# A change to a kernel

A Trainium2 kernel in raw Bass. Each change is traced through the code before it is run; then its result is given, and at the end why.

## The inputs

From the reference program:

~~~python
D_MODEL = 1024
BATCH = 1
SEQ = 512
DEPTH = 1
HEAD_DIM = 64
ROPE_THETA = 10000.0
RMS_EPS = 1e-6
NEG_INF = -1e30
Q_BLOCK = 64
A_HEADS = 8
IDX_HEADS = 8
IDX_DIM = 32
DSA_TOPK_MAX = 256
B_HEADS = 8
B_KV_HEADS = 2
B_GROUP = B_HEADS // B_KV_HEADS
CMP_LEN = 32
CMP_STRIDE = 16
CMP_HIDDEN = 128
SLC_LEN = 64
SLC_TOPN = 16
WINDOW = 512
N_GROUPS = 4
EXPERTS_PER_GROUP = 8
N_EXPERTS = N_GROUPS * EXPERTS_PER_GROUP
TOP_K_INNER = 2
D_EXPERT = 256
MOE_BLOCK = 256
IN_SPLITS = (A_HEADS * HEAD_DIM, HEAD_DIM, HEAD_DIM, IDX_HEADS * IDX_DIM, IDX_DIM, IDX_HEADS,
             B_HEADS * HEAD_DIM, 6 * B_KV_HEADS * HEAD_DIM, 3 * B_HEADS, D_MODEL, D_MODEL)
IN_WIDTH = sum(IN_SPLITS)
SPLIT_POINTS = tuple(int(v) for v in np.cumsum(IN_SPLITS)[:-1])
N_HEADS = 8
QK_NOPE_DIM = 128
QK_ROPE_DIM = 64
V_HEAD_DIM = 128
Q_LORA_RANK = 3 * D_MODEL // 8
KV_LORA_RANK = D_MODEL // 4
Q_BLOCK_2 = 128
CONV_CHANNELS = D_MODEL
CONV_WIDTH = 31
D_FF = 4 * D_MODEL
N_BRANCHES = 2
def setup_inputs(seed=0):
    out = dict(first_inputs(seed))
    for name, value in second_inputs(seed + 1).items():
        if name != "x":
            out[name + "_2"] = value
    for name, value in third_inputs(seed + 2).items():
        if name != "x":
            out[name + "_3"] = value
    return out
def setup_inputs(seed=0):
    import zlib
    import numpy as np
    out = dict(_drawn_inputs(seed))
    spreads = {}
    factors = {'b_group': 8.0, 'fox_bf_3': 4.84}
    for name, (base, spread) in spreads.items():
        noise = np.random.default_rng([zlib.crc32(name.encode()), seed]).standard_normal(out[name].shape)
        drawn = base * np.exp(spread * noise) if base else spread * noise
        out[name] = jnp.asarray(drawn.astype(out[name].dtype))
    for name, factor in factors.items():
        out[name] = (out[name] * factor).astype(out[name].dtype)
    return out
~~~

## The kernel

This version passes the check below. Parts that the changes do not touch are left out, as marked.

~~~python
from collections import deque
from contextlib import ExitStack
import numpy as np
import concourse.bass as bass
from concourse import mybir
ALU = mybir.AluOpType
ACT = mybir.ActivationFunctionType
F32 = mybir.dt.float32
F32R = mybir.dt.float32r
U32 = mybir.dt.uint32
I32 = mybir.dt.int32
AX = mybir.AxisListType.X
P = 128
# ... lines 14 to 73 left out
class Signal:
    def __init__(self, sem):
        self.sem, self.n, self.at = sem, 0, {}
    def __call__(self, key):
        return self.sem, self.at.get(key, 0)
# ... lines 79 to 87 left out
class Lane:
    def __init__(self, engine, own, ends, name):
        self.go, self.own, self.ends, self.name = engine, own, ends, name
        self.passed, self.last, self.tile = {}, None, 0
    def wait_ge(self, sem, val):
        if val and self.passed.get(sem, 0) < val:
            self.passed[sem] = val
            self.go.wait_ge(sem, val)
    def inc(self, signal, key=None, by=1):
        signal.n += by
        if key is not None:
            assert signal.at.get(key, signal.n) == signal.n, key
            signal.at[key] = signal.n
        self.last = (signal.sem, signal.n)
        return signal.sem, by
    def end(self, stage):
        self.ends[stage, self.name] = self.last
    def ended(self, stage, name):
        return self.ends.get((stage, name)) or (self.own.sem, 0)
class Slab:
    def __init__(self, slot, pieces, before):
        self.slot, self.pieces, self.before, self.freed, self.also = slot, pieces, before, None, []
# ... lines 110 to 114 left out
def build(nc, a, out):
    with ExitStack() as ctx:
# ... lines 117 to 139 left out
        tm = [sb(f"t{i}", [P, 512]) for i in range(8)]
        sm = [sb(f"m{i}", [P, 8]) for i in range(24)]
# ... lines 142 to 162 left out
        mm, tp = signal("s_mm"), signal("s_tp")
        ev, hi, own_a = signal("s_ev"), signal("s_hi"), signal("s_act")
        dv, lo, own_v = signal("s_dv"), signal("s_lo"), signal("s_dve")
        pl = signal("s_pl")
# ... lines 167 to 180 left out
        ident, ones = C("ident"), C("ones")
        sw64, sw32 = C("swap64"), C("swap32")
        def vcol(name, k):
            return vec[:, VCOL[name] + k:VCOL[name] + k + 1]
# ... lines 185 to 209 left out
        def stream(slot, w, cols, K=8, ring=(0, 1, 2)):
            s, v = columns(slot, w, cols, K)
            first = len(tiles)
# ... lines 213 to 265 left out
        def turns(e, items, key):
# ... lines 267 to 269 left out
            i.then_inc(*e.inc(tp, key))
# ... lines 271 to 278 left out
            e.go.tensor_tensor(N.acc[:], N.acc[:], N.square(k)[:], ALU.add).then_inc(*e.inc(dv, (N.tag, "add", k)))
# ... lines 280 to 282 left out
        def act_root(e, N):
            e.wait_ge(*mm((N.tag, "sum")))
            e.wait_ge(*dv("eps"))
            e.go.activation(N.root, N.bank[:, 0:NT], ACT.Sqrt, bias=eps, scale=1.0 / N.n).then_inc(*e.inc(ev, (N.tag, "root")))
# ... lines 287 to 301 left out
        def dve_diagonal(e, N):
# ... lines 303 to 308 left out
            e.go.tensor_reduce(N.root, four(N.acc[:]), AX, ALU.add).then_inc(*e.inc(dv, (N.tag, "sum")))
        def act_root_of(e, N):
            e.wait_ge(*dv((N.tag, "sum")))
            e.go.activation(N.root, N.root, ACT.Sqrt, bias=eps, scale=1.0 / N.n).then_inc(*e.inc(ev, (N.tag, "root")))
# ... lines 313 to 392 left out
        first = [(sA[m // 2], wA[m // 2], P * (m % 2), P, None, "rope", qa[:, m, :]) for m in range(4)]
# ... lines 394 to 442 left out
        def p1_act(e):
# ... lines 444 to 453 left out
            for g in range(NG):
# ... lines 455 to 466 left out
                elif kind in ("rope", "both"):
                    f = -0.125 if g < 4 or kind == "both" else 1.0
                    r = nth[g]
                    e.go.activation(dst, b[:], ACT.Copy, scale=f).then_inc(*e.inc(own_a))
# ... lines 471 to 549 left out
        def p1_pe(e):
# ... lines 551 to 560 left out
            for g in range(NG):
                s, w, c, n, i, _, _ = first[g]
# ... lines 563 to 622 left out
        class Turns:
# ... lines 624 to 641 left out
            def take(self, e, key, dst, src):
                e.wait_ge(*tp(key))
# ... lines 644 to 816 left out
        def att1_act(e):
            e.tile_end = gate_t[15]
            e.wait_ge(*dv(("roped", len(turned_) - 1)))
            for t in range(LAST):
                if t < NU:
# ... lines 822 to 825 left out
                    e.wait_ge(*tp(("t", t - 4, 1 if t >= 4 and units1[t - 4][0] == "c" else 0)))
                    if kind == "c":
                        e.go.activation(sv_of(t), sv_of(t), ACT.Exp, scale=-1.0).then_inc(*e.inc(ev, ("exp", t)))
# ... lines 829 to 848 left out
        def att1_dve(e):
            e.tile_end = gate_t[15]
            side = side0 = sel = None
            for t in range(LAST):
                if t < NU:
# ... lines 854 to 857 left out
                    if kind == "c":
                        e.wait_ge(*tp(("t", t - 4, 0)))
# ... lines 860 to 904 left out
                if 0 <= t - 1 < NU and units1[t - 1][0] == "c":
# ... lines 906 to 909 left out
                    e.go.tensor_reduce(S[:, 0:8], sv, AX, ALU.add).then_inc(*e.inc(dv, ("sum", 4 * i)))
# ... lines 911 to 917 left out
                if t in fin_at:
# ... lines 919 to 930 left out
                    if br in (0, 3) and i >= 2:
                        e.wait_ge(*tp(("turn", i - 2, br == 3)))
# ... lines 933 to 940 left out
        class Merge:
            def __init__(self, tag, gate, gcol, yw, src, high, low, done, free, dst, add, rot, bias=None, lead=0):
# ... lines 943 to 946 left out
                for c in range(2):
                    held.append((columns(next(rot), gate, [(gcol + 512 * c, 512)]), columns(next(rot), yw, [(512 * c, 512)])))
                self.order = [("gate", m) for m in range(lead)]
                for m in range(8):
                    self.order += [("gate", m + lead)] if m + lead < 8 else []
                    self.order.append(("wy", m))
                for what, m in self.order:
# ... lines 954 to 956 left out
                    mine.append(len(tiles) - 1)
                    if m % 4 == 3:
                        slabs[sw_].freed = (lo, ("lo", mine[-1]))
        def merge_pe(e, M, src, then=None, banks=None, begun=0):
            for what, m in M.order:
                if what == "gate":
                    if m >= 3:
                        e.wait_ge(*ev((M.tag, "sig", m - 3)))
                    elif banks is not None:
# ... lines 966 to 971 left out
                elif banks is not None:
# ... lines 973 to 976 left out
        def merge_act(e, M, ready=None, then=None):
            for n, (what, m) in enumerate(M.order):
# ... lines 979 to 993 left out
                elif then is not None:
                    then(m)
        def merge_dve(e, M, then=None, between=None):
            for n, (what, m) in enumerate(M.order):
# ... lines 998 to 1012 left out
                if M.bias:
                    i = e.go.scalar_tensor_tensor(out=d, in0=b, scalar=vcol(M.bias, m), in1=g, op0=ALU.add, op1=ALU.mult)
# ... lines 1015 to 1034 left out
        def rotate(*slots_):
            while True:
# ... lines 1037 to 1039 left out
        for j, (c, w_) in enumerate(((0, "w_br_a"), (0, "w_br_b"), (1, "w_br_a"), (1, "w_br_b"))):
            yE_s.append(columns(4 + j, a[w_], [(512 * c, 512)], 4))
            if j >= 2:
                slabs[yE_s[-1][0]].also.append((dv, ("fin", 15)))
        for j in range(16):
# ... lines 1045 to 1047 left out
            yE_t.append(len(tiles) - 1)
# ... lines 1049 to 1055 left out
        def mixE_act(e):
            e.tile_end = E_END - 1
            act_hi(e, yE_t[1])
            for w_ in range(2):
                e.wait_ge(*tp(("turn", NT - 1, w_ == 0)))
# ... lines 1061 to 1087 left out
        def grown(e, k):
            e.go.activation(h[:, k, :], x[:, k, :], ACT.Copy, scale=vcol("norm_ffn", k)).then_inc(*e.inc(ev, ("h2", k)))
        def mixE_dve(e):
            e.tile_end = E_END - 1
            for w_ in range(2):
                e.wait_ge(*tp(("turn", NT - 1, w_ == 1)))
# ... lines 1094 to 1103 left out
            for m in range(8):
# ... lines 1105 to 1107 left out
                e.go.tensor_scalar(lw[:, m, :], lw[:, m, :], vcol("norm_ffn", m), None, ALU.mult).then_inc(*e.inc(dv, ("lw", m)))
# ... lines 1109 to 1153 left out
        c4 = [room(4) for _ in range(8)]
# ... lines 1155 to 1164 left out
        rowb = [room(1024) for _ in range(2)]
        xg = [room(1024) for _ in range(2)]
        xgT = [room(8, P) for _ in range(2)]
# ... lines 1168 to 1170 left out
        assert room.top <= 9216, room.top
# ... lines 1172 to 1195 left out
        def route_pe(e):
# ... lines 1197 to 1210 left out
            products_at(e, [(ps[7][:, i:i + 1], n2.acc[:, P * i:P * i + P], ones[:, 0:1]) for i in range(NT)], ("n2", "sum"))
# ... lines 1212 to 1216 left out
            def spread_columns(bank, v, key):
                items = []
                for i in range(NT):
                    c = v[:, i:i + 1]
                    items.append((bank[:, P * i:P * i + P], bass.AP(tensor=c.tensor, offset=c.offset, ap=[c.ap[0], [0, P]]), ident))
# ... lines 1222 to 1228 left out
        def route_act(e):
            e.wait_ge(*mm("logits"))
            e.go.activation(lgT[0:36, :], ps[6][0:36, :], ACT.Copy).then_inc(*e.inc(ev, "lgT"))
            e.wait_ge(*mm(("n2", "sum")))
            e.wait_ge(*dv("eps"))
            e.go.activation(r2, ps[7][:, 0:4], ACT.Sqrt, bias=eps, scale=1.0 / D).then_inc(*e.inc(ev, ("n2", "root")))
            grown(e, 7)
            e.wait_ge(*dv(("n2", "recip")))
            for i in range(NT):
                for c in range(2):
                    e.wait_ge(*tp(("row", i, c)))
                    e.go.activation(rowb[i][:, 512 * c:512 * c + 512], ps[row_nth[i, c] % 4][:], ACT.Copy, scale=r2[:, i:i + 1]
# ... lines 1241 to 1254 left out
        def route_dve(e):
# ... lines 1256 to 1264 left out
            e.wait_ge(*tp("lg"))
# ... lines 1266 to 1355 left out
        def gather(e, bb):
            s = (in_xg if bb < NMAIN else in_xh)[bb % 2]
            e.wait_ge(*tp(("x", bb - 2, 1)))
# ... lines 1359 to 1366 left out
        moe_w = [[None, None] for _ in range(2 * NB)]
# ... lines 1368 to 1378 left out
        slabs[moe_w[4][0][0]].also += [(tp, ("row", NT - 1, 1))]
        M1 = len(slabs)
        def more_sp(e):
            for h_ in range(2 * NMAIN, 2 * NB):
# ... lines 1383 to 1385 left out
                for j, _ in moe_w[h_]:
# ... lines 1387 to 1452 left out
        def moe_act(e, b0, b1):
            def turned_x(bb):
                for c in range(2):
                    e.wait_ge(*tp(("x", bb, c)))
# ... lines 1457 to 1465 left out
            for bb in range(b0, b1):
# ... lines 1467 to 1469 left out
                e.wait_ge(*tp(("g", bb)))
# ... lines 1471 to 1537 left out
        def if_more(e, v, body, mine, last=None):
# ... lines 1539 to 1562 left out
        def back_act(e):
            def square(n, k0, k1):
                for k in range(k0, k1):
                    e.go.activation(squares[n][:, k, :], x[:, k, :], ACT.Square, scale=(1.0, vcol("norm_final", k))[n]
# ... lines 1567 to 1570 left out
            for k in range(8):
                e.wait_ge(*dv(("xm", NMAIN - 1, k)))
                e.go.activation(hpV[0][:, k, :], x[:, k, :], ACT.Copy, scale=gain34[:, k:k + 1]).then_inc(*e.inc(ev, ("hpV", k)))
# ... lines 1574 to 1581 left out
            e.wait_ge(*mm(("n4", "sum")))
            e.go.activation(roots[1], n4.bank[:, 0:NT], ACT.Copy, scale=1.0 / D).then_inc(*e.inc(ev, "mean4"))
# ... lines 1584 to 1586 left out
        def back_dve(e):
# ... lines 1588 to 1595 left out
            e.conv = e.inputs = 0
# ... lines 1597 to 1610 left out
            e.go.memset(ureg[:, :, 0:30], 0.0).then_inc(*e.inc(dv, "pad2"))
# ... lines 1612 to 1624 left out
        cv, oT = room(8, 512), room(8, 512)
        room.top += 4096
        hb2 = [[room(512) for _ in range(4)] for _ in range(2)]
        cq, ckv = room(3, 512), room(2, 512)
        room.top = ARENA - 2 * 542 - 248
        cw, ureg = room(8, 31), room(2, 542)
        kr = [tabs[:, 2, :], at("krB", 30 * KB, [P, 512])]
        dg = [tabs[:, 3, P * j:P * j + P] for j in range(2)]
# ... lines 1633 to 1642 left out
        def head_weights(j):
            v = slots[8 + j][:, 0:2304].rearrange("p (k n) -> p k n", k=3)
            pieces = []
            for k in range(3):
                src = a["w_uq_2"][P * k:P * k + P, 768 * j:768 * j + 768].rearrange("p (h d) -> p h d", h=4)
                pieces.append((v[:, k, 0:512].rearrange("p (h d) -> p h d", h=4), src[:, :, 0:128]))
                pieces.append((v[:, k, 512:768].rearrange("p (h d) -> p h d", h=4), src[:, :, 128:192]))
            uq.append((slab(8 + j, pieces), v))
# ... lines 1651 to 1657 left out
        for t in fill_t[6:]:
            low_on_pool.add(t)
            slabs[tiles[t][0]].freed = (pl, ("lo", t))
        K1 = len(slabs)
        for s in range(K0, K1):
            if slabs[s].before is None:
                slabs[s].also.append(MOE_END)
# ... lines 1665 to 1671 left out
        def filled(j):
            return (dv if j % 2 else ev)(("fill", j))
        def p2_sp(e):
            e.wait_ge(*MOE_END[0](MOE_END[1]))
            e.go.dma_start(cw, a["conv2T"]).then_inc(*e.inc(in_cw, "cw", 16))
        def p2_pe(e):
# ... lines 1678 to 1719 left out
            for j in range(2, P2_FILL):
                e.wait_ge(*dv(("p2", j)))
                pe_tile(e, fill_t[j], ps[j][:], hpN, (lambda k: pl(("hpN", k))) if j == 2 else None)
# ... lines 1723 to 1750 left out
        def fill_act(e, j):
            if j % 2 == 0:
                e.wait_ge(*mm(("tile", fill_t[j])))
                e.wait_ge(*dv(("fill", j - 1)))
                if j == 0:
                    e.wait_ge(*dv(("scaled", 0)))
                e.go.activation(sig_of(j)[:], fill_bank(j)[:], ACT.Tanh, scale=0.5).then_inc(*e.inc(ev, ("fill", j)))
            act_hi(e, fill_t[j] + 2)
        def fill_dve(e, j):
            m = j // 2
            if j < 2:
                e.wait_ge(*mm(("tile", fill_t[j])))
# ... lines 1763 to 1786 stand in the diff
                        e.go.tensor_scalar(cw, cw, 0.5, None, ALU.mult).then_inc(*e.inc(dv, "cw"))
# ... lines 1788 to 1805 stand in the diff
                                          op1=ALU.mult).then_inc(*e.inc(dv, (tag, k)))
        def p2_pool(e):
            for k in range(8):
                e.wait_ge(*ev(("hpN", k)))
                e.go.tensor_tensor(hpN[1][:, k, :], hpn_u(k)[:], hpN[0][:, k, :].bitcast(F32), ALU.subtract).then_inc(*e.inc(pl, ("hpN", k)))
        def p2_dve(e):
            def take(g):
                e.wait_ge(*mm(("tile", qk_t[g])))
                e.go.tensor_tensor(qk_dst[g], ps[g][:], r34[:], ALU.mult).then_inc(*e.inc(dv, ("p2", g)))
            def norm(k0, k1):
                for k in range(k0, k1):
                    e.wait_ge(*pl(("hpN", k - 2)))
# ... lines 1818 to 1845 left out
            e.go.tensor_tensor(tm[7][:], tm[7][:], cos64, ALU.mult).then_inc(*e.inc(own_v))
            e.wait_ge(*e.last)
            for h_ in range(2):
                e.go.tensor_tensor(half(kr[h_], 64 * h_), half(tm[7], 64 * h_), half(ps[4], 64 * h_), ALU.add
                                   ).then_inc(*e.inc(dv, "kr" if h_ else None))
            e.wait_ge(*dv("pad2"))
            e.wait_ge(*ev("r3row"))
            for j in range(P2_FILL):
                fill_dve(e, j)
# ... lines 1855 to 1861 stand in the diff
        MIDWAY, ENDING = {1: "kn", 0: "vv"}, {3: "qr", 2: "qn"}
        fill_end = [FILL2 * (j + 1) // (16 - P2_FILL) for j in range(16 - P2_FILL)]
        def dealt(t):
            for j, end in enumerate(fill_end):
                if t < end:
                    first = fill_end[j - 1] if j else 0
                    return 24 * j + 24 * max(t + 1 - first, 0) // (end - first)
# ... lines 1869 to 1874 stand in the diff
                if r == 0:
                    e.wait_ge(*(pl if fill_t[j] in low_on_pool else lo)(("lo", fill_t[j])))
                    if j > P2_FILL:
                        e.wait_ge(*filled(j - 1))
                p, k, w_ = pair_of(fill_t[j]), r // 3, r % 3
                i = e.go.matmul(ps[5][:], p[w_ // 2][:, k, :], hpN[w_ % 2][:, k, :], start=r == 0, stop=r == 23)
                if r == 23:
                    i.then_inc(*e.inc(mm, ("tile", fill_t[j])))
                e.fill += 1
        def roped_pair(hh):
            return hb2[hh // 2 % 2][1]
        def head2_pe(e, hh, part):
# ... lines 1887 to 1894 left out
            elif part == "qn":
# ... lines 1896 to 1898 left out
            elif part == "kn":
# ... lines 1900 to 1909 left out
        def head2_act(e, hh, part):
# ... lines 1911 to 1915 left out
            if part == "qr":
                e.wait_ge(*mm(("s2", 4 * (hh - 3) + 3)))
                e.go.activation(roped_pair(hh), ps[3][:], ACT.Copy, scale=-SC2).then_inc(*e.inc(own_a))
                e.wait_ge(*(dv(("qr", hh - 2)) if hh else dv("kr")))
                for q in range(4):
                    to, of = 32 * q, 32 * (q ^ 1)
                    e.go.activation(tm[7][to:to + 32, :], ps[3][of:of + 32, :], ACT.Copy, scale=-SC2 if q % 2 else SC2
                                    ).then_inc(*e.inc(ev if q == 3 else own_a, ("qr", hh) if q == 3 else None))
            elif part == "qn":
                e.wait_ge(*mm(("s2", last)))
                e.go.activation(qn, ps[3][:], ACT.Copy, scale=-SC2).then_inc(*e.inc(ev, ("qn", hh)))
            elif part == "kn":
# ... lines 1928 to 1939 left out
        def att2_pe(e):
            e.fill = 0
# ... lines 1942 to 1952 left out
            for t in range(STEPS2):
                middle = (dealt(t - 1) + dealt(t) + 1) // 2
                ahead = units2[t][0] + 1 if t < NU2 and units2[t][0] < 7 else None
                if t < NU2:
                    hh, i = units2[t]
# ... lines 1958 to 1965 left out
                if ahead is not None and units2[t][1] in MIDWAY:
                    head2_pe(e, ahead, MIDWAY[units2[t][1]])
                fill_pe(e, middle)
                if t == NU2 + 1:
                    e.wait_ge(*ev(("e2", NU2 - 2)))
                    pe_tile(e, mN[0].tiles[0], ps[0][:], hpN)
                if 0 <= t - 2 < NU2:
                    i, s = units2[t - 2][1], tm[(t - 2) % 4]
                    b = turns2.bank(("t2", t - 2))
                    turns2.wait(e, ("t2", t - 2))
# ... lines 1976 to 1982 stand in the diff
                    vv, p = hb2[hh % 2][3], tm[4 + (t - 3) % 2]
                    e.wait_ge(*turns2.taken(("t2", t - 3)))
                    e.wait_ge(*ev(("vv", hh)))
                    e.wait_ge(*ev(("oT", hh - 1)))
                    products(e, ps[4][:, P * i:P * i + P], [(vv[:, P * j:P * j + P], p[:, P * j:P * j + P]) for j in range(i + 1)],
                             ("o2", t - 3))
                fill_pe(e, dealt(t))
                if ahead is not None and units2[t][1] in ENDING:
                    head2_pe(e, ahead, ENDING[units2[t][1]])
        def att2_act(e):
            for part in ("qr", "qn", "kn", "vv"):
                head2_act(e, 0, part)
            for t in range(STEPS2):
                ahead = units2[t][0] + 1 if t < NU2 and units2[t][0] < 7 else None
                if t < NU2:
                    hh, i = units2[t]
                    s, m, n = tm[t % 4], sm[t % 12], P * (i + 1)
                    e.wait_ge(*dv(("mx2", t, "two")))
                    e.wait_ge(*tp(("t2", t - 4)))
                    e.go.activation(s[:, 0:n], ps[t % 2][:, 0:n], ACT.Exp, bias=m[:, 0:1], scale=-1.0, accum_out=m[:, 2:3]
                                    ).then_inc(*e.inc(ev, ("e2", t)))
                if 0 <= t - 2 < NU2:
                    i, p = units2[t - 2][1], tm[4 + (t - 2) % 2]
                    e.wait_ge(*mm(("o2", t - 4)))
                    e.wait_ge(*dv(("x3", 7)))
                    turns2.take(e, ("t2", t - 2), p[:, 0:P * (i + 1)], turns2.bank(("t2", t - 2))[:, 0:P * (i + 1)])
                if 0 <= t - 3 < NU2 and units2[t - 3][1] == 0:
                    hh = units2[t - 3][0]
                    e.wait_ge(*mm(("o2", t - 3)))
                    e.go.activation(oT[:, hh, :], ps[4][:], ACT.Copy).then_inc(*e.inc(ev, ("oT", hh)))
                if ahead is not None and units2[t][1] in MIDWAY:
                    head2_act(e, ahead, MIDWAY[units2[t][1]])
                for j in fills_at(t):
# ... lines 2016 to 2021 stand in the diff
                if t == NU2 + 1:
                    act_hi(e, mN[0].tiles[1])
# ... lines 2024 to 2038 stand in the diff
                e.go.scalar_tensor_tensor(out=x[:, k, :], in0=x[:, k, :], scalar=vcol("norm_final", k), in1=r3row[:],
                                          op0=ALU.mult, op1=ALU.mult).then_inc(*e.inc(dv, ("x3", k)))
            for t in range(STEPS2):
                if 0 <= t - 1 < NU2:
                    m = sm[(t - 1) % 12]
                    e.wait_ge(*ev(("e2", t - 1)))
                    e.go.reciprocal(m[:, 3:4], m[:, 2:3]).then_inc(*e.inc(dv, ("rc2", t - 1)))
                if t < NU2:
                    hh, i = units2[t]
                    b, m, n = ps[t % 2], sm[t % 12], P * (i + 1)
                    e.wait_ge(*mm(("s2", t)))
                    e.go.tensor_tensor_reduce(out=b[:, 0:n], in0=b[:, 0:n], in1=cm(i), scale=1.0, scalar=3e38, op0=ALU.add,
                                              op1=ALU.min, accum_out=m[:, 0:1]).then_inc(*e.inc(dv, ("mx2", t, "two")))
                if t < NU2 and units2[t][1] == 2 and units2[t][0] < 7 and units2[t][0] % 2:
                    head2_dve(e, units2[t][0] + 1)
# ... lines 2054 to 2058 left out
                conv_dve(e, CONV2)
                for j in fills_at(t):
                    fill_dve(e, j)
        n_ln = Norm("nln", 8, D, tm[4], tm[5:7], roots[0], ps[7])
        def ln_pe(e, m):
            if m == 3:
                e.wait_ge(*dv(("qr", 7)))
                e.wait_ge(*pl(("cvadd", 7)))
                products(e, ps[6][:], [(ones, tm[7][:])], "cvsum")
            if m == 5:
                e.wait_ge(*ev(("vv", 7)))
                pe_sum(e, n_ln)
            if m == 6:
                pe_spread(e, n_ln)
# ... lines 2073 to 2079 stand in the diff
        def ln_act(e, m):
            if m == 4:
                for k in range(8):
                    e.wait_ge(*dv(("cv0", k)))
                    act_square(e, n_ln, k, cv[:, k, :])
            if m == 5:
                act_root(e, n_ln)
            if m == 7:
                for k in range(8):
                    e.wait_ge(*dv(("cvn", k)))
                    e.go.activation(cv[:, k, :], cv[:, k, :], ACT.Silu, bias=vcol("conv_ln_b_2", k)).then_inc(*e.inc(ev, ("cvs", k)))
        def last_taps(e, n):
            conv_dve(e, 8 if n < 8 else len(taps2))
        def ln_dve(e, m):
            if m == 4:
                e.wait_ge(*mm("cvsum"))
                e.wait_ge(*tp(("t2", NU2 - 1)))
                e.go.tensor_scalar(tm[3][:], ps[6][:], 1.0 / D, None, ALU.mult).then_inc(*e.inc(own_v))
                e.wait_ge(*e.last)
                for k in range(8):
                    e.go.tensor_tensor(cv[:, k, :], cv[:, k, :], tm[3][:], ALU.subtract).then_inc(*e.inc(dv, ("cv0", k)))
# ... lines 2101 to 2105 left out
            if m == 6:
                dve_row(e, n_ln)
                scaled(e, n_ln, cv, cv, "conv_ln_g_2", "cvn")
        merged2 = at("merged2", 144 * KB, [P, 8, 512])
        mo = oT
# ... lines 2111 to 2114 left out
        mN = [Merge("mNa", w2, 2752, a["w_o_attn_2"], oT, hiN, at("oT_lo", 96 * KB, [P, 8, 512], F32R), lambda k: ev(("oT", k)),
                    [(mm, ("o2", NU2 - 1))], merged2, False, rot, lead=2)]
        mN.append(Merge("mNb", w2, 3776, a["w_pw2_2"], cv, hiN, at("cv_lo", 80 * KB, [P, 8, 512], F32R), lambda k: ev(("cvs", k)),
                        [(mm, ("tile", mN[0].wy[7]))], merged2, True, rot, "b_pw2_2", lead=1))
        oN = [t for c in range(2) for t in stream(next(rot), a["w_out_2"], [(512 * c, 512)])]
        slabs[N_FIRST].also.append((mm, ("qn", 7)))
        slabs[N_FIRST + 1].also += [(mm, ("s2", NU2 - 1)), (mm, ("qn", 7)), (pl, ("lo", fill_t[15]))]
# ... lines 2122 to 2124 left out
        def mixN_act(e):
# ... lines 2126 to 2136 left out
            for m in range(8):
                e.wait_ge(*pl(("x6", m)))
                e.go.activation(hpN[0][:, m, :], x[:, m, :], ACT.Copy, scale=vcol("norm_mlp_pre_2", m)).then_inc(*e.inc(ev, ("hpF", m)))
            act_root_of(e, n7)
        def add_norm(e, N, src, gain, tag, then):
            dve_recip(e, N)
            dve_row(e, N)
            for k in range(8):
                e.go.scalar_tensor_tensor(out=src[:, k, :], in0=src[:, k, :], scalar=vcol(gain, k), in1=N.bank[:], op0=ALU.mult,
# ... lines 2146 to 2150 left out
        def add_pool(e, src, tag):
            for k in range(8):
                e.wait_ge(*dv((tag, "part", k)))
                e.go.tensor_tensor(x[:, k, :], x[:, k, :], src[:, k, :], ALU.add).then_inc(*e.inc(pl, (tag, k)))
        def norm_split_dve(e, N, gain, hp, tag, bufs, then=None):
# ... lines 2156 to 2159 left out
            for k in range(8):
                e.wait_ge(*dv((tag, k - len(bufs))))
                e.go.scalar_tensor_tensor(out=bufs[k % len(bufs)][:], in0=x[:, k, :], scalar=vcol(gain, k), in1=N.bank[:], op0=ALU.mult,
# ... lines 2163 to 2174 left out
        def mixN_dve(e):
# ... lines 2176 to 2183 left out
            def low(k):
                e.wait_ge(*ev(("hpF", k)))
                e.go.scalar_tensor_tensor(out=hpN[1][:, k, :], in0=x[:, k, :], scalar=vcol("norm_mlp_pre_2", k),
# ... lines 2187 to 2190 left out
        def mixN_pe(e):
            banks = [ev(("e2", NU2 - 2)), ev(("e2", NU2 - 1)), turns2.taken(("t2", NU2 - 1)), ev(("vv", 7)), ev(("oT", 7)), filled(15)]
# ... lines 2193 to 2209 left out
        yF = cv
# ... lines 2211 to 2222 left out
        def ffn_pe(e):
            def first_k(k):
                e.wait_ge(*pl(("x6", k)))
# ... lines 2226 to 2251 left out
        def ffn_act(e):
# ... lines 2253 to 2281 left out
            for k in range(8):
                e.wait_ge(*pl(("x8", k)))
                e.go.activation(hpU[0][:, k, :], x[:, k, :], ACT.Copy, scale=vcol("norm_g_3", k)).then_inc(*e.inc(ev, ("hpU", k)))
            act_root_of(e, n9)
        def ffn_dve(e):
# ... lines 2287 to 2320 left out
            def lowU(k):
                e.wait_ge(*ev(("hpU", k)))
                e.go.scalar_tensor_tensor(out=hpU[1][:, k, :], in0=x[:, k, :], scalar=vcol("norm_g_3", k),
# ... lines 2324 to 2338 left out
        raws = [room(515) for _ in range(2)]
        ig, aM, Am = (room(512) for _ in range(3))
# ... lines 2341 to 2350 left out
        for hh in range(4):
            ml_t.append(stream(next(rot), w3, [(256 * hh, 256), (1024 + 256 * hh, 256)])
# ... lines 2353 to 2358 left out
        for hh in range(8):
            fox_t.append(stream(next(rot), w3, [(5128 + 1024 * q + P * hh, P) for q in range(4)]))
        SP_ = len(slabs)
        m3.append(Merge("m3b", w3, 12304, a["w_branch_3"][1], y3, hi3, lo3, lambda k: dv(("take", ("F", "ot", 4 * k + 3))),
                        [(mm, ("F", "o", 31)), (dv, ("take", ("F", "ot", 31)))], merged3, True, rot, lead=1))
        for g in range(4):
            pool_t.append(stream(next(rot), w3, [(9232 + 256 * g, 256), (10256 + 256 * g, 256)]))
        m3.append(Merge("m3c", w3, 13328, a["w_branch_3"][2], y3, hi3, lo3, lambda k: dv(("yP", k)),
# ... lines 2367 to 2374 left out
        def gates_pe(e):
# ... lines 2376 to 2387 left out
            for k in range(8):
                e.wait_ge(*pl(("x8", k)))
# ... lines 2390 to 2398 left out
        def gates_act(e):
            e_ = tm[1]
            def tap0(q):
                e.wait_ge(*dv(("M", "ev", q, 0)))
                e.go.activation(hb3[1][:, q, :], raws[q % 2][:, 0:512], ACT.Copy, scale=conv3[:, channel(0, q), 0:1]
# ... lines 2404 to 2415 left out
            e.go.activation(e_[0:12, :], e_[0:12, :], ACT.Exp, scale=-1.0).then_inc(*e.inc(own_a))
# ... lines 2417 to 2426 left out
            e.go.activation(ig[0:4, :], ig[0:4, :], ACT.Exp, scale=-1.0).then_inc(*e.inc(ev, "floor"))
# ... lines 2428 to 2432 left out
            for q in range(4):
                b = hb3[1][:, q, :]
                e.wait_ge(*dv(("M", "cv", 0, q)))
# ... lines 2436 to 2438 left out
        def conv3_dve(e, hh, q):
            r, o, ch = raws[q % 2], hb3[(hh + 1) % 2][:, q, :], channel(hh, q)
            e.wait_ge(*ev(("M", "tap0", q, hh)))
            for k in range(1, 4):
                if k > 1:
                    e.wait_ge(*e.last)
                e.go.scalar_tensor_tensor(out=o, in0=r[:, k:k + 512], scalar=conv3[:, ch, k:k + 1], in1=o, op0=ALU.mult,
                                          op1=ALU.add).then_inc(*e.inc(dv if k == 3 else own_v, ("M", "cv", hh, q) if k == 3 else None))
        def take0(e, q):
            e.wait_ge(*mm(("tile", ml_t[0][q])))
            dst = tm[7][:]
            if q < 4:
                e.wait_ge(*dv(("M", "cv", 0, q - 2)))
                dst = raws[q % 2][:, 3:515]
            e.go.tensor_tensor(dst, SM.bank(q, 0)[:], r9[:], ALU.mult).then_inc(*e.inc(dv, ("M", "ev", q, 0)))
        def gates_pool(e):
            for k in range(8):
                e.wait_ge(*ev(("hp3", k)))
                e.go.tensor_tensor(hp3[1][:, k, :], tm[4 + k % 3][:], hp3[0][:, k, :].bitcast(F32), ALU.subtract
                                   ).then_inc(*e.inc(pl, ("hp3", k)))
        def gates_dve(e):
# ... lines 2460 to 2463 left out
            def norm(k0, k1):
                for k in range(k0, k1):
                    e.wait_ge(*pl(("hp3", k - 3)))
                    g.scalar_tensor_tensor(out=tm[4 + k % 3][:], in0=x[:, k, :], scalar=vcol("norm_g_3", k), in1=r9[:], op0=ALU.mult,
# ... lines 2468 to 2501 left out
            e.wait_ge(*tp(("M", "v0", 0)))
# ... lines 2503 to 2507 left out
        def gates_dve2(e):
            e.wait_ge(*tp("cols"))
            e.go.tensor_copy(cols3.rearrange("p a b -> p (a b)"), ps[0][:, 0:32]).then_inc(*e.inc(dv, "cols"))
        def spread(rows, n, r):
            idc = ident[0:n, r:r + 1]
# ... lines 2513 to 2525 left out
        class Stage3:
            def __init__(self, tag, plan, n, units, lag):
                self.tag, self.units, self.lag = tag, units, lag
                keys, self.nth, self.evicted = [], {}, []
                for t in range(-1, n):
                    if 0 <= t - 2 < units:
                        keys.append((tag, "t", t - 2))
                    if 0 <= t - lag < units:
                        keys.append((tag, "ot", t - lag))
                    for q, hh in plan[t]:
                        if q in ("v0", "v1", "v"):
                            keys.append((tag, q, hh))
                        else:
                            self.nth[q, hh] = len(self.evicted)
                            self.evicted.append((tag, "ev", q, hh))
# ... lines 2541 to 2571 left out
        def ml_pe(e):
# ... lines 2573 to 2576 left out
            for t in range(-1, NM):
# ... lines 2578 to 2604 left out
                for q, hh in plan_m[t]:
# ... lines 2606 to 2618 left out
                    else:
# ... lines 2620 to 2622 left out
                        if q == 0 and hh < 2:
                            arrived = row9 if hh == 0 else lambda k: pl(("hp3", k))
# ... lines 2625 to 2628 left out
        def ml_take(e, key, mine):
# ... lines 2630 to 2637 left out
            elif key[1] == "ot":
# ... lines 2639 to 2644 left out
        def ml_act(e):
            def exp(t):
                if 0 <= t < 16:
# ... lines 2648 to 2650 left out
                    e.go.activation(w[:, 0:n], w[:, 0:n], ACT.Exp, bias=cols3[:, i, hh:hh + 1], scale=-1.0).then_inc(*e.inc(ev, ("M", "e", t)))
            def silu(hh, m):
                b = hb3[(hh + 1) % 2][:, m, :]
                e.wait_ge(*dv(("M", "cv", hh, m)))
                e.go.activation(b, b, ACT.Silu).then_inc(*e.inc(ev, ("M", "silu", hh, m)))
            for t in range(-1, NM):
                if 0 <= t - 2 < 16:
                    ml_take(e, ("M", "t", t - 2), False)
                if 0 <= t - 3 < 16:
                    m = sm[(t - 3) % 12]
# ... lines 2661 to 2663 left out
                if 0 <= t - 4 < 16:
                    m = sm[(t - 4) % 12]
# ... lines 2666 to 2669 left out
                for q, hh in plan_m[t]:
# ... lines 2671 to 2683 left out
                    if q < 4:
                        r, o, ch = raws[q % 2], hb3[(hh + 1) % 2][:, q, :], channel(hh, q)
                        e.wait_ge(*dv(("M", "cv", hh, q - 2) if q >= 2 else ("M", "cv", hh - 1, q + 2)))
# ... lines 2687 to 2689 left out
                        e.go.activation(o, r[:, 0:512], ACT.Copy, scale=conv3[:, ch, 0:1]).then_inc(*e.inc(ev, ("M", "tap0", q, hh)))
                    else:
                        e.wait_ge(*tp(("M", "v0", hh) if q == 5 else ("M", "v1", hh - 1)))
# ... lines 2693 to 2698 left out
        def ml_dve(e):
            def wt(t):
                if 0 <= t < 16:
# ... lines 2702 to 2705 left out
                    e.wait_ge(*tp(("M", "t", t - 3)))
                    e.go.tensor_tensor(tm[t % 3][:, 0:n], hb3[(hh + 1) % 2][:, 6, 0:n], cm(i), ALU.add).then_inc(*e.inc(dv, ("M", "wt", t)))
            for t in range(-1, NM):
                if 0 <= t < 16:
                    hh, i = unit3[t]
                    n, w, m = P * (i + 1), tm[t % 3], sm[t % 12]
# ... lines 2712 to 2723 left out
                if 0 <= t - 3 < 16:
                    m = sm[(t - 3) % 12]
                    e.wait_ge(*mm(("M", "o", t - 3)))
                    e.wait_ge(*dv(("M", "rc", t - 3)))
                    e.wait_ge(*tp(("M", "ot", t - 7)))
                    e.go.tensor_scalar(oM(t - 3), ps[4 + (t - 3) % 2][:, 0:256], m[:, 3:4], None, ALU.mult
                                       ).then_inc(*e.inc(dv, ("M", "o", t - 3)))
                if 0 <= t - 4 < 16:
                    m = sm[(t - 4) % 12]
                    e.wait_ge(*ev(("M", "sq", t - 4)))
                    e.go.tensor_scalar(m[:, 5:6], m[:, 4:5], 1.0 / 256, 1e-6, ALU.mult, ALU.add).then_inc(*e.inc(dv, ("M", "ms", t - 4)))
                if 0 <= t - 5 < 16:
                    m = sm[(t - 5) % 12]
# ... lines 2737 to 2742 left out
                for q, hh in plan_m[t]:
                    if q in ("v0", "v1"):
                        ml_take(e, ("M", q, hh), True)
                    elif q == "row":
                        if hh == 0:
                            gates_dve2(e)
                    elif hh:
# ... lines 2750 to 2763 left out
        def gz_act(e):
            for j, t in enumerate(gz_t):
# ... lines 2766 to 2769 left out
                if j == 3:
                    e.go.activation(pick[:], ident[:, 4:12], ACT.Copy).then_inc(*e.inc(own_a))
                    e.go.activation(Bc_hi[:], Bc, ACT.Copy).then_inc(*e.inc(ev, "Bc"))
        def gz_dve(e):
# ... lines 2774 to 2776 left out
            for j, t in enumerate(gz_t):
# ... lines 2778 to 2780 left out
                if j % 4 < 2:
                    i = e.go.scalar_tensor_tensor(out=y3[:, k, :], in0=y3[:, k, :], scalar=vcol("ml_norm_g_3", k), in1=tm[j % 3][:],
# ... lines 2783 to 2792 left out
        fb = [room(4, 512) for _ in range(2)]
        fg = [room(512) for _ in range(3)]
# ... lines 2795 to 2850 left out
        def fox_take(e, key, mine):
# ... lines 2852 to 2859 left out
            elif key[1] == "ot":
                hh, i = unit3[key[2]]
                e.wait_ge(*tp(key))
# ... lines 2863 to 2869 left out
        def fox_act(e):
            for t in range(-1, NF):
                if 0 <= t < 32:
                    hh, i = unit3[t]
                    w, m, n = tm[t % 4], sm[t % 12], P * (i + 1)
                    e.wait_ge(*dv(("F", "mx", t)))
                    e.go.activation(w[:, 0:n], w[:, 0:n], ACT.Exp, bias=m[:, 0:1], scale=-1.0, accum_out=m[:, 2:3]).then_inc(*e.inc(ev, ("F", "e", t)))
                if 0 <= t - 2 < 32:
                    fox_take(e, ("F", "t", t - 2), False)
                for q, hh in plan_f[t]:
# ... lines 2880 to 2891 left out
                    if q == 0:
                        i_ = e.go.activation(buf[:, 0, :], b[:], ACT.Copy, scale=-128 ** -0.5)
                    elif q == 1:
                        i_ = e.go.activation(buf[:, 1, :], b[:], ACT.Copy)
                    elif q == 2:
                        e.wait_ge(*tp(("F", "v", hh - 1)))
# ... lines 2898 to 2902 left out
        def fox_dve(e):
            def wt(t):
                if 0 <= t < 32:
# ... lines 2906 to 2909 left out
                    e.wait_ge(*tp(("F", "t", t - 4)))
                    e.go.tensor_tensor(tm[t % 4][:, 0:n], fb[hh % 2][:, 3, 0:n], cm(i), ALU.add).then_inc(*e.inc(dv, ("F", "wt", t)))
            for t in range(-1, NF):
# ... lines 2913 to 2924 left out
                if 0 <= t - 3 < 32:
# ... lines 2926 to 2928 left out
                    e.wait_ge(*tp(("F", "ot", t - 7)))
# ... lines 2930 to 3170 left out
        with nc.Block() as block:
            @block.sync
            def _(e):
                sp_program(Lane(e, own_s, ends, "sp"))
            @block.tensor
            def _(e):
                pe_program(Lane(e, own_t, ends, "pe"))
            @block.scalar
            def _(e):
                act_program(Lane(e, own_a, ends, "act"))
            @block.vector
            def _(e):
                dve_program(Lane(e, own_v, ends, "dve"))
            @block.gpsimd
            def _(e):
# ... lines 3186 to 3223 left out
~~~

## The check

Each version is built for the chip and then run in the instruction-level simulator with its race detector on. The run must end, and the outputs must be finite and agree with the reference within bounds. A version can fail by a data race, a semaphore race, a deadlock, NaN or inf, wrong values, a read of memory that it has not written, or a refusal by the build. The simulator fills memory that was never written with NaN and refuses most reads of bytes that still belong to an earlier tile.

## Change 1, to the kernel above

~~~diff
--- before.py
+++ after.py
@@ -1763,24 +1763,30 @@
                 e.go.tensor_tensor(fill_bank(j)[:], fill_bank(j)[:], r34[:], ALU.mult).then_inc(*e.inc(dv, ("scaled", j)))
             dve_lo(e, fill_t[j] + 2)
             if j % 2:
-                while e.conv < 32 * (m - 1):
+                while e.conv < tap_start[max(m - 1, 0)]:
                     conv_dve(e, 1)
                 e.wait_ge(*ev(("fill", j - 1)))
                 e.wait_ge(*mm(("tile", fill_t[j])))
                 e.wait_ge(*dv(("cv", m - 2, 30)))
+                e.wait_ge(*ev(("cx", m - 2, SHARED - 1)))
                 if j == 1:
                     e.wait_ge(*dv(("scaled", 1)))
                 e.go.scalar_tensor_tensor(out=ureg[:, m % 2, 30:542], in0=sig_of(j)[:], scalar=1.0, in1=fill_bank(j)[:], op0=ALU.add,
                                           op1=ALU.mult).then_inc(*e.inc(dv, ("fill", j)))
                 e.inputs = m + 1
-        taps2 = [(m, k) for m in range(8) for k in range(32)]
+        SHARED = 6
+        def shared(m):
+            return SHARED if m < 7 else 0
+        taps2 = [(m, k) for m in range(8) for k in range(shared(m), 32)]
+        tap_start = [taps2.index((m, shared(m))) for m in range(8)]
         def conv_dve(e, n):
             for _ in range(n):
                 if e.conv >= len(taps2) or taps2[e.conv][0] >= e.inputs:
                     return
                 m, k = taps2[e.conv]
+                first, summed = shared(m), cv[:, 7, :]
                 b, u = ps[6 + k % 2][:], ureg[:, m % 2, min(k, 30):min(k, 30) + 512]
-                if k == 0:
+                if k == first:
                     e.wait_ge(*dv(("fill", 2 * m + 1)))
                     if m == 0:
                         e.wait_ge(*in_cw("cw"))
@@ -1788,18 +1794,39 @@
                         e.wait_ge(*dv(("ckv", 1)))
                     e.wait_ge(*dv("cw"))
                     e.wait_ge(*dv(("cv", m - 1, 31)))
-                    i = e.go.tensor_scalar(b, u, cw[:, m, 0:1], vcol("conv_b_2", m), ALU.mult, ALU.add)
-                elif k == 1:
-                    i = e.go.tensor_scalar(b, u, cw[:, m, 1:2], None, ALU.mult)
+                    i = e.go.tensor_scalar(b, u, cw[:, m, k:k + 1], vcol("conv_b_2", m), ALU.mult, ALU.add)
+                elif k == first + 1:
+                    i = e.go.tensor_scalar(b, u, cw[:, m, k:k + 1], None, ALU.mult)
                 elif k < 31:
                     e.wait_ge(*dv(("cv", m, k - 2)))
-                    i = e.go.scalar_tensor_tensor(out=cv[:, m, :] if k == 30 else b, in0=u, scalar=cw[:, m, k:k + 1], in1=b,
+                    if k == 30:
+                        e.wait_ge(*pl(("cvs", m - 1)))
+                    i = e.go.scalar_tensor_tensor(out=summed if k == 30 else b, in0=u, scalar=cw[:, m, k:k + 1], in1=b,
                                                   op0=ALU.mult, op1=ALU.add)
                 else:
                     e.wait_ge(*dv(("cv", m, 30)))
-                    i = e.go.tensor_tensor(cv[:, m, :], cv[:, m, :], b, ALU.add)
+                    i = e.go.tensor_tensor(summed, summed, b, ALU.add)
                 i.then_inc(*e.inc(dv, ("cv", m, k)))
                 e.conv += 1
+        def tap_room(k):
+            return oT[:, 6 + k % 2, :]
+        def shared_act(e, m, k):
+            e.wait_ge(*dv(("fill", 2 * m + 1)))
+            e.wait_ge(*dv("cw"))
+            if k:
+                last = (m, k - 2) if k > 2 else (m - 1, SHARED - k)
+                e.wait_ge(*pl(("cx", *last)))
+            e.go.activation(tap_room(k) if k else cv[:, m, :], ureg[:, m % 2, k:k + 512], ACT.Copy, scale=cw[:, m, k:k + 1]
+                            ).then_inc(*e.inc(ev, ("cx", m, k)))
+        def shared_pool(e, m, k):
+            if k:
+                e.wait_ge(*ev(("cx", m, k)))
+                e.wait_ge(*pl(("cx", m, k - 1)))
+                e.go.tensor_tensor(cv[:, m, :], cv[:, m, :], tap_room(k), ALU.add).then_inc(*e.inc(pl, ("cx", m, k)))
+        def shared_sum_pool(e, m):
+            e.wait_ge(*dv(("cv", m, 31)))
+            e.wait_ge(*pl(("cx", m, SHARED - 1)))
+            e.go.tensor_tensor(cv[:, m, :], cv[:, m, :], cv[:, 7, :], ALU.add).then_inc(*e.inc(pl, ("cvs", m)))
         def scaled(e, N, dst, src, gain, tag):
             for k in range(N.K):
                 e.go.scalar_tensor_tensor(out=dst[:, k, :], in0=src[:, k, :], scalar=vcol(gain, k), in1=N.bank[:], op0=ALU.mult,
@@ -1855,7 +1882,7 @@
         units2 = [(hh, i) for hh in range(8) for i in (3, 2, 1, 0)]
         NU2 = len(units2)
         STEPS2 = NU2 + 3
-        FILL2 = 34
+        FILL2 = 32
         CONV2 = 7
         turns2 = Turns([("t2", t) for t in range(NU2)], lambda k: False, (2,))
         SC2 = 192 ** -0.5
@@ -1869,6 +1896,17 @@
             return 24 * len(fill_end)
         def fills_at(t):
             return [P2_FILL + j for j, end in enumerate(fill_end) if end == t + 1]
+        shared_at, done_at = {}, {}
+        conv, inputs, left = 0, 2, [(m, k) for m in range(7) for k in range(SHARED)]
+        for t in range(STEPS2):
+            shared_at[t] = [left.pop(0) for _ in range(2) if left and left[0][0] < inputs]
+            for _ in range(CONV2):
+                if conv < len(taps2) and taps2[conv][0] < inputs:
+                    if taps2[conv][1] == 31 and taps2[conv][0] < 7:
+                        done_at.setdefault(t, []).append(taps2[conv][0])
+                    conv += 1
+            inputs += sum(j % 2 for j in fills_at(t))
+        assert not left and sum(len(v) for v in done_at.values()) == 7
         def fill_pe(e, upto):
             while e.fill < upto:
                 j, r = P2_FILL + e.fill // 24, e.fill % 24
@@ -1976,7 +2014,7 @@
                     e.wait_ge(*ev(("e2", t - 2)))
                     e.wait_ge(*pl(("dg2", t - 2)))
                     for j in range(i + 1):
-                        r = e.go.matmul(b[:, P * j:P * j + P], s[:, P * j:P * j + P], dg[t % 2], start=True, stop=True)
+                        r = e.go.transpose(b[:, P * j:P * j + P], s[:, P * j:P * j + P], ident)
                     r.then_inc(*e.inc(tp, ("t2", t - 2)))
                 if 0 <= t - 3 < NU2:
                     hh, i = units2[t - 3]
@@ -2016,6 +2054,8 @@
                     fill_act(e, j)
                 if ahead is not None and units2[t][1] in ENDING:
                     head2_act(e, ahead, ENDING[units2[t][1]])
+                for m, k in shared_at[t]:
+                    shared_act(e, m, k)
                 if t == NU2:
                     e.tile_end = N_END + 1
                     act_hi(e, mN[0].tiles[0])
@@ -2024,15 +2064,19 @@
         def att2_pool(e):
             for t in range(STEPS2):
                 if 0 <= t - 1 < NU2:
+                    s = tm[(t - 1) % 4][:, 0:P * (units2[t - 1][1] + 1)]
                     e.wait_ge(*dv(("rc2", t - 1)))
-                    e.wait_ge(*tp(("t2", t - 3)))
-                    e.go.tensor_scalar(dg[(t - 1) % 2], ident, sm[(t - 1) % 12][:, 3:4], None, ALU.mult).then_inc(*e.inc(pl, ("dg2", t - 1)))
+                    e.go.tensor_scalar(s, s, sm[(t - 1) % 12][:, 3:4], None, ALU.mult).then_inc(*e.inc(pl, ("dg2", t - 1)))
                 for j in fills_at(t):
                     if j + 2 < 16:
                         u = fill_t[j + 2]
                         e.wait_ge(*hi(("hi", u)))
                         p = pair_of(u)
                         e.go.tensor_tensor(p[1], tiles[u][1], p[0].bitcast(F32), ALU.subtract).then_inc(*e.inc(pl, ("lo", u)))
+                for m, k in shared_at.get(t - 1, []):
+                    shared_pool(e, m, k)
+                for m in done_at.get(t - 1, []):
+                    shared_sum_pool(e, m)
         def att2_dve(e):
             head2_dve(e, 0)
             for k in range(8):
@@ -2073,7 +2117,7 @@
         def conv_sum_pool(e):
             e.wait_ge(*dv(("qr", 6)))
             for k in range(1, 8):
-                e.wait_ge(*dv(("cv", k, 31)))
+                e.wait_ge(*(dv(("cv", 7, 31)) if k == 7 else pl(("cvs", k))))
                 e.wait_ge(*pl(("cvadd", k - 1)))
                 e.go.tensor_tensor(tm[7][:], cv[:, 0, :] if k == 1 else tm[7][:], cv[:, k, :], ALU.add
                                    ).then_inc(*e.inc(pl, ("cvadd", k)))
~~~

### Trace

1. The diff in order.
- fill_dve: the catch-up bound becomes `tap_start[max(m - 1, 0)]`. A wait on `ev(("cx", m - 2, SHARED - 1))` is added before `ureg[:, m % 2, 30:542]` is rewritten.
- taps2: taps 0 to 5 of channels 0 to 6 leave DVE. DVE sums now go to `cv[:, 7, :]`, guarded by `pl(("cvs", m - 1))`.
- New helpers: ACT writes `cv[:, m, :]` (k=0) or `oT[:, 6 + k % 2, :]`. Pool adds those into `cv[:, m, :]`, then adds `cv[:, 7, :]`.
- FILL2 goes from 34 to 32. The tables `shared_at` and `done_at` are new.
- att2_pe: the matmul with `dg` becomes a transpose with `ident`.
- att2_act calls shared_act. att2_pool scales `tm` in place and calls the new pool helpers.
- conv_sum_pool waits on `cvs` for k below 7.

2. Transpose and scaling. Pool waits `dv(("rc2", t - 1))`, and DVE's reciprocal follows `ev(("e2", t - 1))`, so the exp tile exists before Pool rewrites it. PE waits both `e2` and `dg2`. ACT overwrites `tm[t % 4]` only after `tp(("t2", t - 4))`. The scaling is per row (query partition), done before the transpose. The old product s.T @ diag(rc) gives the same numbers. All Pool operands are in SBUF. Closed by `e.wait_ge(*pl(("dg2", t - 2)))`.

3. Is `cv[:, 7, :]` safe as a shared scratch? DVE (m,30) waits `pl(("cvs", m - 1))`, the Pool add that read the previous sum. Pool's `cvs` add waits `dv(("cv", m, 31))`. For m=7 DVE runs all 32 taps into the same place after `cvs` 6, and that is the final channel 7. For m=0 the key is absent and `self.at.get(key, 0)` gives no wait, which is right. The bias is added once, by DVE's first tap. Closed.

4. Schedule by hand. `inputs` starts at 2, consistent with P2_FILL = 4, though its definition is left out. With 12 fills, fill_end = 2, 5, 8, 10, 13, 16, 18, 21, 24, 26, 29, 32. Odd fills 5, 7, 9, 11, 13, 15 come at t = 4, 9, 15, 20, 25, 31. Shared taps go two per step: channels 0 and 1 at t=0..5, channel 2 at 6..8, channel 3 at 10..12, channel 4 at 16..18, channel 5 at 21..23, channel 6 at 26..28. All 42 are dealt, so `not left` holds. With P2_FILL = 5, fill 13 still lands at t=25, so channel 6 keeps its place.

5. DVE count: 26 taps each for seven channels is 182, plus 32 is 214. At seven per step, limited by inputs: 35 after t=4, 70 after t=9, 104 after t=14, 130 after t=19, 156 after t=24, 182 after t=29. The last tap of channel 6 is index 181, at t=29, so `done_at[29]` holds 6, and seven entries exist. The assertion passes.

6. Can the new waits form a cycle? First trip: ACT (0,4) at t=2 waits Pool (0,2). Pool does that in loop 2, after `rc2` 1, which DVE gives at the head of step 2. Fill 5 on DVE at t=4 waits ACT (0,5), issued at t=2. Middle: DVE (2,30) is index 76 at t=10, while `cvs` 1 sits in Pool loop 8. Last: `cvs` 6 is in Pool loop 30 and needs (6,31) of DVE step 29; DVE (7,30) is index 212, reached after the att2 steps by `last_taps`. No wait points forward. No cycle.

7. `ureg` reuse: channel m's fill overwrites the half read by ACT taps of m-2. `ev(("cx", m - 2, SHARED - 1))` is the last of them, and the Trainium skill's VectorE and PSUM pages describe the ACT queue as strict FIFO. For the DVE taps, `dv(("cv", m - 2, 30))` stands. Closed.

8. Room reuse among taps: k=1 waits (m-1,5), k=2 waits (m-1,4), k>2 waits (m,k-2). Each is the Pool reader of the same parity room. Closed for taps against taps.

9. Who else writes `oT[:, 6, :]`? ACT does `e.go.activation(oT[:, hh, :], ps[4][:], ACT.Copy)` at the step with `units2[t - 3][1] == 0`. For hh=6 that is unit 27, so t=30. The last even tap is (6,4): ACT writes it at t=28, and Pool reads it in loop 29, through `shared_at.get(t - 1, [])`. Does ACT's step 30 write wait for that Pool read? Its own wait is `mm(("o2", 27))`.

10. Chain behind that wait. PE issues o2 27 in step 30, after the transpose of unit 28, which waits `pl(("dg2", 28))`. Pool issues dg2 28 at the head of loop 29; (6,4) and (6,5) come after it in the same loop. So PE's wait proves only the part before the read. The next Pool count, dg2 29, is waited by PE in step 31, after o2 27.

11. Other waits ACT meets before that write. In steps 28 to 30: `tp(("t2", t - 4))` reaches unit 26; take reaches `tp(("t2", 28))`, again dg2 28. `dv(("mx2", 30, "two"))` stands on DVE's step 29, whose taps are (6,27) to (6,31). Tap (6,30) waits `cvs` 5, Pool loop 25. DVE waits `cvs` 6 only at (7,30). The taps (6,4) and (6,5) of ACT in step 28 wait Pool (6,2) and (6,3). Units 28 to 31 have `ahead` None, so no head2 parts run. Pool's `lo` for the last fill tile is given at t=25, where j=13. Some bodies, such as act_hi, are left out; the printed lines give no wait on Pool's count for (6,4).

12. Thus Pool's read `tap_room(4)` = `oT[:, 6, :]` and ACT's write of head 6 are unordered. Timing favours the read, since after dg2 28 Pool goes straight on while PE transposes and ACT evicts, but nothing orders it. FILL2 = 32 only brings the ACT writes ahead of ACT's step 30; it does not reach Pool's lagging read.

13. `oT[:, 7, :]`: the last read is (6,5) in loop 29, and ACT writes head 7 at t=34 behind o2 31, hence dg2 31 in Pool loop 32. By then `s_pl` has passed (6,5). Closed.

14. conv_sum_pool reads `cv[:, k, :]` after `cvs` k for k=2..6. `cv[:, 0, :]` is covered by the cumulative count of `cvs` 1 on the same `s_pl`. k=7 uses `dv(("cv", 7, 31))`. Later readers follow `cvadd` 7. Closed.

15. Weighing: the arithmetic, the counts and the other reuses hold. The one open place is head 6's slot of oT, read by Pool for tap (6,4) and overwritten by ACT with no wait between. If the data won the race the numbers would be right, but a race detector should report the pair. The forecast is a data race in SBUF between Pool and ACT.

Verdict before the run: it fails with a data race (chance of passing: 17 in 100).

### Result

The version failed with a data race.

~~~text
RaceCondition: Single-core race (core 0)
WRITE(arena_76) without proper synchronization with prior op READ(arena_76) which is Pool instruction #108, but this WRITE is only synchronized with Pool instructions through #107.
Prior Instruction I-21998 :  PL TensorTensor wait:S[s_pl]>=85 out=[dt.float32@arena_76_set+3072:[[20480, 128], [1, 512]]] in=[dt.float32@arena_76_set+3072:[[20480, 128], [1, 512]], dt.float32@arena_76_set+7168:[[20480, 128], [1, 512]]] op=AluOpType.add  update:S[s_pl]++1
Current Instruction I-14900 : ACT Activation wait:S[s_mm]>=767 out=[dt.float32@arena_76_set+7168:[[20480, 128], [1, 512]]] in=[dt.float32@ps4_set:[[512, 128], [1, 512]], 0, 1, 0] func=ActivationFunctionType.Copy  update:S[s_ev]++1
~~~

## Trying a fix

Steps 9 to 12 found it. Pool #108, reading `arena_76_set+7168`, is the add of tap (6,4); I-14900 is ACT's head 6 write of `oT`, waiting `s_mm` 767, hence Pool only through #107. `s_pl` 85 is the reader's own wait.

~~~diff
--- before.py
+++ after.py
@@ -2048,4 +2048,6 @@
                     hh = units2[t - 3][0]
                     e.wait_ge(*mm(("o2", t - 3)))
+                    if hh >= 6:
+                        e.wait_ge(*pl(("cx", 6, hh - 2)))
                     e.go.activation(oT[:, hh, :], ps[4][:], ACT.Copy).then_inc(*e.inc(ev, ("oT", hh)))
                 if ahead is not None and units2[t][1] in MIDWAY:
~~~

Head 6 now waits for Pool's add of (6,4) and head 7 for (6,5), the last readers of the two rooms. Pool gives both in loop 29, which needs `rc2` 28 and ACT's taps of step 28, all before ACT's step 30, so no cycle appears. Head 7 was already ordered through `dg2` 31. The remaining risk is a later fault, in the convolution sum or left-out code, that the race hid. Chance of passing: 85 in 100.

The patched version passed the check.

The run confirms that the added wait closes the reported race and that the check finds no other fault behind it; the patched version was not run on a chip. The patch cures the fault: it orders the pair. Its head 7 half is more than needed, since that order held already. ACT's head 6 write now waits for Pool's add of (6,4); it may still overlap the add of (6,5), which reads the other room. No printed line shows another place to mend.

## Why change 1 failed

A write must be ordered after the earlier read of the same bytes; an engine's earlier instruction does not vouch for its next one. The Trainium skill's architecture overview says engines run in parallel and unsynchronised access to shared memory is a real hazard, so a late Pool read would add head 6's output into the convolution (not run). Before the change, no printed Pool line used `oT` as scratch.

The trace in hindsight. The forecast was right. Steps 9 to 12 decided it. Step 7 is false in its citation: "the Trainium skill's VectorE and PSUM pages describe the ACT queue as strict FIFO". It is the PSUM and TensorE pages that state it; the conclusion stands. Step 3's words "DVE runs all 32 taps into the same place after `cvs` 6" are also false: taps 0 to 29 of channel 7 go to `ps[6 + k % 2]` with no wait on `cvs` 6, and only taps 30 and 31 write `cv[:, 7, :]`; its conclusion stands. Step 4 rests on a left-out P2_FILL, and step 11 on left-out bodies; the message settles step 11's doubt, since ACT was synchronised only through the instruction before the read. Step 13's closing of head 7 holds by the code. The trace named no second fault, and the patched version showed none.

To carry over. When a change borrows a not yet written output buffer as scratch for another engine, check that the buffer's real writer is ordered, directly or through a chain of waits, after that engine's last scratch read, and not merely after an earlier instruction of the same engine.
